# A change to a kernel

A Trainium2 kernel in Tile. Each change is traced through the code before it is run; then its result is given, and at the end why.

## The inputs

From the reference program:

~~~python
D_MODEL = 1024
BATCH = 1
SEQ = 512
DEPTH = 1
CHUNK = 128
RET_HEADS = 4
RET_DK = 128
RET_DV = 256
RET_QK_W = RET_HEADS * RET_DK
RET_V_W = RET_HEADS * RET_DV
SGU_GROUPS = 4
SGU_W = 1024
SGU_GW = SGU_W // SGU_GROUPS
D_FF = 2816
CONV_W = 3
ROPE_BASE = 10000.0
EPS = 1e-6
IN_SPLITS = (RET_QK_W, RET_QK_W, RET_V_W, RET_V_W, SGU_W, SGU_W, D_MODEL, D_MODEL)
IN_W = sum(IN_SPLITS)
HEAD_DIM = 64
A_HEADS = 8
A_KV_HEADS = 2
IDX_HEADS = 8
IDX_DIM = 64
TOPK_MAX = 256
B_HEADS = 8
B_KV_HEADS = 2
WINDOW = 128
Q_BLOCK = 128
D_FF_2 = 4 * D_MODEL
ROPE_THETA = 10000.0
RMS_EPS = 1e-6
LN_EPS = 1e-6
A_Q = A_HEADS * HEAD_DIM
A_KV = A_KV_HEADS * HEAD_DIM
IDX_Q = IDX_HEADS * IDX_DIM
B_Q = B_HEADS * HEAD_DIM
B_KV = B_KV_HEADS * HEAD_DIM
SPLIT_SIZES = (A_Q, A_KV, A_KV, IDX_Q, IDX_DIM, IDX_HEADS, B_Q, B_KV, B_KV, D_MODEL, D_MODEL)
D_IN = sum(SPLIT_SIZES)
_drawn_inputs = setup_inputs
def setup_inputs(seed=0):
    out = dict(first_inputs(seed))
    for name, value in second_inputs(seed + 1).items():
        if name != "x":
            out[name + "_2"] = value
    return out
def setup_inputs(seed=0):
    import zlib
    import numpy as np
    out = dict(_drawn_inputs(seed))
    spreads = {}
    factors = {'sgu_ln_b': 3.733,
     'b_spatial': 4.121,
     'conv_b': 3.042,
     'attn_norm_w_2': 8.0,
     'idx_k_norm_w_2': 8.0,
     'idx_k_norm_b_2': 8.0,
     'sinks_2': 41.012,
     'mlp_norm_w_2': 4.093,
     'final_norm_w_2': 8.05}
    for name, (base, spread) in spreads.items():
        noise = np.random.default_rng([zlib.crc32(name.encode()), seed]).standard_normal(out[name].shape)
        drawn = base * np.exp(spread * noise) if base else spread * noise
        out[name] = __import__('jax').numpy.asarray(drawn.astype(out[name].dtype))
    for name, factor in factors.items():
        out[name] = (out[name] * factor).astype(out[name].dtype)
    return out
~~~

## The kernel

This version passes the check below.

~~~python
from contextlib import ExitStack
import concourse.bass as bass
import concourse.tile as tile
from concourse import mybir
from concourse._compat import with_exitstack
F32 = mybir.dt.float32
F32R = mybir.dt.float32r
AF = mybir.ActivationFunctionType
ALU = mybir.AluOpType
AX = mybir.AxisListType
PSUM = bass.MemoryType.PSUM
P = 128
T = 512
NT = 4
D = 1024
KD = 8
EPS = 1e-6
FF1 = 2816
NEG = -3.0e38
CUT = -3.2e38
GONE = -3.4e38
MASKED = -1.0e30
NB_RAW = 3
NB_SPLIT = 5
LEAD = 3
LAG_N, LAG_T, LAG_V = 0.5, 1, 1
SWA_EVERY = 0.75
TOP_EVERY = 0.4
ATT_EVERY = 0.7
COLS = [
    ("sgu_ln_g", 8), ("sgu_ln_b", 8),
    ("conv_w0", 44), ("conv_w1", 44), ("conv_w2", 44), ("conv_b", 44),
]
COL_OFF = {}
_o = 0
for _n, _w in COLS:
    COL_OFF[_n] = _o
    _o += _w
NCOLS = _o
ROWS = [
    ("g_pre_mix", 1024), ("g_post_mix", 1024), ("g_pre_ffn", 1024), ("g_post_ffn", 1024),
    ("attn_norm_w_2", 1024), ("mlp_norm_w_2", 1024), ("final_norm_w_2", 1024), ("b_spatial", 512),
    ("idx_k_norm_w_2", 64), ("idx_k_norm_b_2", 64), ("sinks_2", 8), ("ret_decay_logit", 8),
]
ROW_OFF = {}
_o = 0
for _n, _w in ROWS:
    ROW_OFF[_n] = (_o, _w)
    _o += _w
NROWS = _o
class Weave:
    def __init__(self):
        self.tasks = []
        self.cur = 1.0
        self.inside = False
    def spawn(self, gen, lag=0):
        t = {"gen": gen, "cd": lag, "done": False}
        self.tasks.append(t)
        return t
    def run(self, gen):
        t = self.spawn(gen)
        self._step(t)
        if not self.inside:
            t["cd"] += self.cur
        return t
    def _step(self, t):
        try:
            t["cd"] += next(t["gen"])
        except StopIteration:
            t["done"] = True
            self.tasks.remove(t)
    def tick(self, w=1.0):
        self.inside = True
        for t in list(self.tasks):
            if t["done"]:
                continue
            t["cd"] -= w
            while t["cd"] <= 1e-6 and not t["done"]:
                self._step(t)
        self.inside = False
    def finish(self, ts):
        if isinstance(ts, dict):
            ts = [ts]
        while any(not t["done"] for t in ts):
            self.tick(0.5)
@with_exitstack
def tile_kernel(
    ctx: ExitStack,
    tc: tile.TileContext,
    x_in, cols_in, rows_in, wsp_in, tabs1_in, tabs2_in,
    w_in, w_ret_o, w_sgu_o, w_out, w_up, w_down,
    w_in_2, w_branch_a_2, w_branch_b_2, w_out_2, w_up_2, w_down_2,
    out,
):
    nc = tc.nc
    ctx.enter_context(tc.manual_schedule())
    const = ctx.enter_context(tc.tile_pool(name="const", bufs=1))
    gpool = ctx.enter_context(tc.tile_pool(name="gpool", bufs=2))
    small = ctx.enter_context(tc.tile_pool(name="small", bufs=48))
    big = ctx.enter_context(tc.tile_pool(name="big", bufs=13))
    wraw = ctx.enter_context(tc.tile_pool(name="wraw", bufs=NB_RAW))
    wsplit = ctx.enter_context(tc.tile_pool(name="wsplit", bufs=NB_SPLIT))
    tp = ctx.enter_context(tc.tile_pool(name="tp", bufs=3))
    tp2 = ctx.enter_context(tc.tile_pool(name="tp2", bufs=9))
    pp = ctx.enter_context(tc.tile_pool(name="pp", bufs=8, space=PSUM))
    wv = Weave()
    def bigt(shape, name, dt=F32):
        return big.tile(shape, dt, tag="big", name=name)
    def tmp(shape, name, dt=F32):
        return tp.tile(shape, dt, tag="t4", name=name)
    def tmp2(shape, name, dt=F32):
        return tp2.tile(shape, dt, tag="t2", name=name)
    def ps(name="ps"):
        return pp.tile([P, 512], F32, tag="ps", name=name)
    def sm(w, name):
        return small.tile([P, 16], F32, tag="sm", name=name)[:, :w]
    def split(hi, lo, src, eng=None):
        nc.scalar.activation(hi, src, AF.Copy)
        (eng or nc.vector).tensor_tensor(lo, src, hi.bitcast(F32), ALU.subtract)
    plan = []
    def a_units(src, c0, nf):
        return [(src, 0, KD, c0 + f * P, P) for f in range(nf)]
    def b_units(src, c0, ncol=512):
        nk = 1024 // ncol
        return [(src, k0, min(nk, KD - k0), c0, ncol) for k0 in range(0, KD, nk)]
    def down_units(src, K):
        return [(src, k0, 2, c * 512, 512) for k0 in range(0, K, 2) for c in range(2)]
    plan += a_units(w_in, 3072, 8)
    plan += b_units(w_in, 4096) + b_units(w_in, 4608)
    plan += b_units(w_in, 0) + b_units(w_in, 512)
    plan += a_units(w_sgu_o, 0, 8)
    plan += b_units(w_in, 1024) + b_units(w_in, 1536)
    plan += a_units(w_in, 2048, 8)
    plan += a_units(w_in, 6144, 8)
    plan += a_units(w_in, 5120, 8)
    plan += a_units(w_ret_o, 0, 8)
    plan += down_units(w_out, KD)
    for f in range(22):
        plan += a_units(w_up, f * P, 1) + a_units(w_up, FF1 + f * P, 1)
    plan += down_units(w_down, 22)
    plan += b_units(w_in_2, 768, 256) + b_units(w_in_2, 1024, 328)
    plan += b_units(w_in_2, 1352) + b_units(w_in_2, 1864, 256)
    plan += b_units(w_in_2, 0) + b_units(w_in_2, 512, 256)
    plan += a_units(w_in_2, 3144, 8)
    plan += [(w_branch_b_2, 0, 4, c * 256, 256) for c in range(4)]
    plan += a_units(w_in_2, 2120, 8)
    plan += [(w_branch_a_2, 0, 4, c * 256, 256) for c in range(4)]
    plan += down_units(w_out_2, KD)
    plan += a_units(w_up_2, 0, 32)
    plan += down_units(w_down_2, 32)
    class Stream:
        def __init__(self):
            self.raw, self.ready = {}, {}
            self.n_dma = self.n_hi = self.n_split = self.n_taken = self.n_done = 0
            self.eng = nc.vector
        def pump(self, limit=NB_RAW):
            while self.n_dma < len(plan) and self.n_dma - self.n_split < limit:
                src, k0, nk, c0, ncol = plan[self.n_dma]
                t = wraw.tile([P, nk, ncol], F32, tag="wr", name="wr")
                nc.sync.dma_start(
                    out=t,
                    in_=src[k0 * P:(k0 + nk) * P, c0:c0 + ncol].rearrange("(k p) n -> p k n", p=P))
                self.raw[self.n_dma] = t
                self.n_dma += 1
        def flush(self):
            while self.n_split < self.n_hi:
                i = self.n_split
                hi, lo = self.ready[i]
                self.eng.tensor_tensor(lo, self.raw.pop(i), hi.bitcast(F32), ALU.subtract)
                self.n_split += 1
                self.pump()
        def advance(self, lead):
            self.flush()
            while (self.n_hi < self.n_dma and self.n_hi - self.n_done < NB_SPLIT
                   and self.n_hi < self.n_taken + lead):
                _, _, nk, _, ncol = plan[self.n_hi]
                hi = wsplit.tile([P, nk, ncol], F32R, tag="wh", name="wh")
                lo = wsplit.tile([P, nk, ncol], F32R, tag="wl", name="wl")
                nc.scalar.activation(hi, self.raw[self.n_hi], AF.Copy)
                self.ready[self.n_hi] = (hi, lo)
                self.n_hi += 1
        def take(self, unit):
            assert plan[self.n_taken] == unit, (self.n_taken, plan[self.n_taken][1:], unit[1:])
            i = self.n_taken
            self.n_taken += 1
            if i >= self.n_hi:
                self.advance(0)
            if i >= self.n_split:
                self.flush()
            return self.ready.pop(i)
        def done(self, n=1):
            self.n_done += n
    W = Stream()
    def tick(w=1.0):
        W.advance(LEAD)
        wv.tick(w)
    def mm(q, lhs, rhs, start, stop):
        nc.tensor.matmul(q, lhs[0], rhs[0], start=start, stop=False)
        nc.tensor.matmul(q, lhs[0], rhs[1], start=False, stop=False)
        nc.tensor.matmul(q, lhs[1], rhs[0], start=False, stop=stop)
    class Act:
        def __init__(self, name, K):
            n = (K + 3) // 4
            self.hi = [bigt([P, 4, T], name + "h", F32R) for _ in range(n)]
            self.lo = [bigt([P, 4, T], name + "l", F32R) for _ in range(n)]
        def at(self, k, a, b):
            return self.hi[k // 4][:, k % 4, a:b], self.lo[k // 4][:, k % 4, a:b]
    def wslice(u, k, a, b):
        return u[0][:, k, a:b], u[1][:, k, a:b]
    def dense_a(units, act, evac, first=0, K=KD, pend=None):
        fi = 0
        held = []
        w = K / KD
        if pend:
            wv.finish(pend[:2])
        for un in units:
            u = W.take(un)
            for f in range(un[4] // P):
                q = ps()
                if len(held) < first:
                    wv.cur = w / 2
                    for k in range(K):
                        mm(q[:, :256], wslice(u, k, f * P, (f + 1) * P), act.at(k, 0, 256),
                           k == 0, k == K - 1)
                    held.append((u, q))
                    tick(w / 2)
                    if len(held) == first:
                        wv.finish(pend)
                        for u_, q_ in held:
                            for k in range(K):
                                mm(q_[:, 256:], wslice(u_, k, 0, P), act.at(k, 256, T),
                                   k == 0, k == K - 1)
                            W.done()
                            evac(fi, q_)
                            fi += 1
                            tick(w / 2)
                    continue
                wv.cur = 0.5
                for k in range(K):
                    mm(q, wslice(u, k, f * P, (f + 1) * P), act.at(k, 0, T), k == 0, k == K - 1)
                    if k == 3 and K == 8:
                        tick(0.5)
                if f == un[4] // P - 1:
                    W.done()
                evac(fi, q)
                fi += 1
                tick(0.5)
    def dense_b(units, act, evac):
        dense_bs([(units, evac)], act, [(0, 1, 2, 3)])
    def dense_bs(chunks, act, groups, pend=None):
        us = {}
        for gi, g in enumerate(groups):
            for ci, (units, evac) in enumerate(chunks):
                qs = {}
                for i, un in enumerate(units):
                    ncol = un[4]
                    if gi == 0:
                        us[ci, i] = W.take(un)
                    wv.cur = un[2] * max(ncol, 256) / 2048
                    for t in g:
                        if i == 0:
                            qs[t] = ps()
                            if pend:
                                wv.finish(pend[t])
                        for k in range(un[2]):
                            mm(qs[t][:, :ncol], act.at(un[1] + k, t * P, (t + 1) * P),
                               wslice(us[ci, i], k, 0, ncol), un[1] + k == 0, un[1] + k == KD - 1)
                        if i == len(units) - 1:
                            evac(t, qs[t])
                        if t % 2 == 1 and t != g[-1]:
                            tick(wv.cur)
                    if gi == len(groups) - 1:
                        W.done()
                    tick(wv.cur)
    def down(src, K, act_pair, finish):
        units = down_units(src, K)
        q2 = [[ps(), ps()] for _ in range(NT)]
        n = K // 2
        tail = []
        for kp in range(n):
            a = act_pair(kp)
            for c in range(2):
                u = W.take(units[2 * kp + c])
                if kp >= n - 2:
                    tail.append((kp, c, a, u))
                    continue
                for t in range(NT):
                    for k in range(2):
                        mm(q2[t][c], a(k, t * P, (t + 1) * P), wslice(u, k, 0, 512),
                           kp == 0 and k == 0, False)
                W.done()
                wv.cur = 1.0
                tick()
        for t in range(NT):
            for c in range(2):
                for kp, c_, a, u in tail:
                    if c_ != c:
                        continue
                    for k in range(2):
                        mm(q2[t][c], a(k, t * P, (t + 1) * P), wslice(u, k, 0, 512),
                           False, kp == n - 1 and k == 1)
                if t == NT - 1:
                    W.done(2)
                tick(0.5)
                wv.cur = 0
                finish(t, c, q2[t])
    def rows(name):
        o, w = ROW_OFF[name]
        return bass.AP(tensor=rows_in.tensor, offset=rows_in.offset + o, ap=[[0, P], [1, w]])
    def gload(name, eng=None):
        t = gpool.tile([P, D], F32, tag="g", name="g")
        (eng or nc.gpsimd).dma_start(out=t, in_=rows(name))
        nc.vector.tensor_scalar(t, t, 32.0, None, op0=ALU.mult)
        return t
    def col(name, i, n=1):
        o = COL_OFF[name] + i
        return cols[:, o:o + n]
    run = wv.run
    nhalf = const.tile([P, 1], F32, name="nhalf")
    nc.vector.memset(nhalf, -0.5)
    junk = const.tile([P, D], mybir.dt.bfloat16, name="junk")
    nc.scalar.activation(junk[:, 0:1], nhalf, AF.Gelu_apprx_tanh)
    x0 = [bigt([P, 2, D], "x0") for _ in range(2)]
    def load_x(t):
        nc.sync.dma_start(out=x0[t // 2][:, t % 2, :], in_=x_in[t * P:(t + 1) * P, :])
    load_x(0)
    g_pre = gload("g_pre_mix", nc.scalar)
    cols = const.tile([P, NCOLS], F32, name="cols")
    nc.scalar.dma_start(out=cols, in_=cols_in)
    load_x(1)
    W.pump(1)
    load_x(2)
    load_x(3)
    W.pump()
    wsp = const.tile([P, 512], F32, tag="wsp", name="wsp")
    nc.sync.dma_start(out=wsp, in_=wsp_in)
    tabs1 = const.tile([P, NT, 192], F32, tag="tabs", name="tabs1")
    nc.sync.dma_start(out=tabs1, in_=tabs1_in.rearrange("(t p) c -> p t c", p=P))
    dec = const.tile([P, 8], F32, name="dec")
    nc.sync.dma_start(out=dec, in_=rows("ret_decay_logit"))
    idxn = const.tile([P, 2, 64], F32, name="idxn")
    nc.sync.dma_start(out=idxn[:, 0, :], in_=rows("idx_k_norm_w_2"))
    nc.sync.dma_start(out=idxn[:, 1, :], in_=rows("idx_k_norm_b_2"))
    sinkb = const.tile([P, 8], F32, name="sinkb")
    nc.sync.dma_start(out=sinkb, in_=rows("sinks_2"))
    ident = const.tile([P, P], F32, name="ident")
    nc.gpsimd.memset(ident, 0.0)
    nc.gpsimd.affine_select(ident, ident, [[-1, P]], ALU.not_equal, 1.0, 0, 1)
    warm = ps()
    for _ in range(14):
        nc.tensor.transpose(warm[:, :P], ident, ident)
    ones = tmp2([P, P], "ones")
    nc.vector.memset(ones, 1.0)
    rb = tmp([P, 2, 512], "rb")
    nc.gpsimd.dma_start(out=rb[:, 1, :], in_=rows("b_spatial"))
    def rpow(src, eps, name):
        r = sm(1, name)
        nc.gpsimd.tensor_scalar(r, src, eps, None, op0=ALU.add)
        nc.gpsimd.tensor_tensor(r, r, nhalf, ALU.pow)
        return r
    def rms(xt):
        ss = sm(1, "ss")
        nc.scalar.activation(junk, xt, AF.Square, accum_out=ss)
        return rpow(ss, D * EPS, "rstd")
    def norm_T(t, xt, g, dst, lag=0.5):
        r = rms(xt)
        yield lag
        xn = tmp([P, D], "xn")
        nc.vector.scalar_tensor_tensor(xn, xt, r, g, ALU.mult, ALU.mult)
        yield lag
        for half in range(2):
            q = ps()
            for i in range(4):
                k = half * 4 + i
                nc.tensor.transpose(q[:, i * P:(i + 1) * P], xn[:, k * P:(k + 1) * P], ident)
            sl = slice(t * P, (t + 1) * P)
            split(dst.hi[half][:, :, sl], dst.lo[half][:, :, sl], q.rearrange("p (a b) -> p a b", a=4))
    def transposes(q, src, n):
        for i in range(n):
            nc.tensor.transpose(q[:, i * P:(i + 1) * P], src[:, i * P:(i + 1) * P], ident)
    def rope(q, dst, H, hf, cos, sin, grouped=False):
        n = H * 2 * hf
        v = q[:, :n].rearrange("p (h s c) -> p h s c", h=H, s=2)
        ta, tb = tmp2([P, n], "rope"), tmp2([P, n], "rope")
        a, b = (i.rearrange("p (h s c) -> p h s c", h=H, s=2) for i in (ta, tb))
        nc.vector.tensor_tensor(a, v, cos[:, None, None, :].to_broadcast([P, H, 2, hf]), ALU.mult)
        for s in range(2):
            nc.vector.tensor_tensor(
                b[:, :, s, :], v[:, :, 1 - s, :],
                sin[:, s, :][:, None, :].to_broadcast([P, H, hf]), ALU.mult)
        if grouped:
            a, b = (i.rearrange("p (g j c) -> p g j c", g=2, j=4) for i in (ta, tb))
            dst = dst.rearrange("p (j g) s c -> p g j (s c)", g=2)
        nc.gpsimd.tensor_tensor(dst, a, b, ALU.add)
    def post_norm(t, q, g):
        ss = sm(2, "ss2")
        nc.scalar.activation(junk[:, :512], q[0], AF.Square, accum_out=ss[:, 0:1])
        yield 99
        nc.scalar.activation(junk[:, :512], q[1], AF.Square, accum_out=ss[:, 1:2])
        s1 = sm(1, "ss1")
        nc.gpsimd.tensor_tensor(s1, ss[:, 0:1], ss[:, 1:2], ALU.add)
        r = rpow(s1, D * EPS, "rstd2")
        y = tmp([P, D], "y")
        for c in range(2):
            sl = slice(c * 512, (c + 1) * 512)
            nc.vector.scalar_tensor_tensor(y[:, sl], q[c], r, g[:, sl], ALU.mult, ALU.mult)
            eng = (nc.gpsimd, nc.vector)[c]
            eng.tensor_tensor(xrow(t)[:, sl], xrow(t)[:, sl], y[:, sl], ALU.add)
        yield 0.5
    def post_chain(norms, t, c, q, g, g_next, dst):
        if c == 0:
            def chain():
                yield from post_norm(t, q, g)
                yield from norm_T(t, xrow(t), g_next, dst)
            norms.append(run(chain()))
        else:
            norms[t]["cd"] = 0
            wv._step(norms[t])
            norms[t]["cd"] += wv.cur
    hT = Act("hT", KD)
    norms = [run(norm_T(t, x0[t // 2][:, t % 2, :], g_pre, hT)) for t in range(2)]
    W.advance(1)
    wv.finish(norms)
    W.advance(2)
    norms += [run(norm_T(t, x0[t // 2][:, t % 2, :], g_pre, hT)) for t in range(2, NT)]
    uT = [bigt([P, 4, T], "uT") for _ in range(2)]
    dense_a(a_units(w_in, 3072, 8), hT,
            lambda f, q: nc.scalar.activation(uT[f // 4][:, f % 4, :], q, AF.Gelu_apprx_tanh),
            first=4, pend=norms)
    z = [bigt([P, 2, D], "z") for _ in range(2)]
    znorms = []
    def zrow(t):
        return z[t // 2][:, t % 2, :]
    def z_norm(t):
        st = sm(12, "bn")
        for i in range(2):
            nc.vector.bn_stats(st[:, i * 6:(i + 1) * 6], zrow(t)[:, i * 512:(i + 1) * 512])
        mv = sm(2, "mv")
        nc.vector.bn_aggr(mv, st.rearrange("p (a b) -> p a b", a=2))
        r = rpow(mv[:, 1:2], EPS, "rz")
        yield 0.5
        nc.vector.tensor_scalar(zrow(t), zrow(t), mv[:, 0:1], r, op0=ALU.subtract, op1=ALU.mult)
    state = {}
    def sgu():
        q = ps()
        nc.tensor.matmul(q, ones, wsp, start=True, stop=True)
        nc.scalar.activation(rb[:, 0, :], q, AF.Copy)
        sguT = Act("sgu", 8)
        state["sgu"] = sguT
        ad = tmp([P, 8, P], "ad")
        for ci in range(8):
            g = ci // 2
            nc.vector.scalar_tensor_tensor(
                ad[:, ci, :], rb[:, 0, g * P:(g + 1) * P], col("sgu_ln_b", ci),
                rb[:, 1, g * P:(g + 1) * P], ALU.mult, ALU.add)
        yield 9.5
        wv.finish(znorms)
        ys = []
        def sp(ci):
            split(sguT.hi[ci // 4][:, ci % 4, :], sguT.lo[ci // 4][:, ci % 4, :], ys[ci])
        for ci in range(8):
            g = ci // 2
            q = ps()
            for n in range(NT):
                nc.tensor.matmul(
                    q[:, n * P:(n + 1) * P], zrow(n)[:, ci * P:(ci + 1) * P], wsp[:, g * P:(g + 1) * P],
                    start=True, stop=True)
            y = tmp2([P, T], "sg")
            nc.vector.scalar_tensor_tensor(
                y.rearrange("p (a b) -> p a b", a=4), q.rearrange("p (a b) -> p a b", a=4),
                col("sgu_ln_g", ci), ad[:, ci, :][:, None, :].to_broadcast([P, 4, P]),
                ALU.mult, ALU.add)
            nc.gpsimd.tensor_tensor(y, uT[ci // 4][:, ci % 4, :], y, ALU.mult)
            ys.append(y)
            yield 0.5
            if ci:
                sp(ci - 1)
        sp(7)
    sgu_task = run(sgu())
    for c in range(2):
        def ev(t, q, c=c):
            nc.scalar.activation(zrow(t)[:, c * 512:(c + 1) * 512], q, AF.Gelu_apprx_tanh)
            if c == 1:
                znorms.append(run(z_norm(t)))
        dense_b(b_units(w_in, 4096 + c * 512), hT, ev)
    lg = const.tile([P, 8], F32, name="lg")
    dd = None
    def log_gamma():
        na = sm(8, "d1")
        nc.vector.tensor_scalar(na, dec, -1.0, None, op0=ALU.mult)
        nc.vector.tensor_tensor(na, na, dec, ALU.min)
        e = sm(8, "d2")
        nc.scalar.activation(e, na, AF.Exp)
        s = sm(8, "d3")
        nc.vector.tensor_scalar(s, e, 2.0, None, op0=ALU.add)
        nc.vector.reciprocal(s, s)
        nc.vector.tensor_tensor(s, s, e, ALU.mult)
        s2 = sm(8, "d4")
        nc.vector.tensor_tensor(s2, s, s, ALU.mult)
        p = sm(8, "d5")
        nc.vector.tensor_scalar(p, s2, 1.0 / 17, None, op0=ALU.mult)
        for n in (15, 13, 11, 9, 7, 5, 3):
            nc.vector.scalar_tensor_tensor(p, p, 1.0 / n, s2, ALU.add, ALU.mult)
        nc.vector.scalar_tensor_tensor(p, p, 1.0, s, ALU.add, ALU.mult)
        nc.vector.tensor_scalar(lg, dec, 0.0, None, op0=ALU.min)
        nc.vector.scalar_tensor_tensor(lg, p, -2.0, lg, ALU.mult, ALU.add)
    def decay(hd):
        dd = tmp([P, 896], "dd")
        nc.gpsimd.iota(dd, [[1, 896]], base=-384, channel_multiplier=-1,
                       allow_small_or_imprecise_dtypes=True)
        a = tmp([P, 896], "arg")
        nc.vector.tensor_scalar(a, dd, 0.0, lg[:, 4 + hd:5 + hd], op0=ALU.min, op1=ALU.mult)
        nc.vector.tensor_scalar(dd, dd, 0.0, lg[:, hd:hd + 1], op0=ALU.max, op1=ALU.mult)
        nc.vector.tensor_tensor(a, dd, a, ALU.subtract)
        nc.scalar.activation(a, a, AF.Exp)
        return a
    qT = bigt([P, 4, T], "qT")
    def ret_rope(q, t, dst):
        tb = tmp2([P, 4, 2, 64], "rq")
        rope(q, tb, 4, 64, tabs1[:, t, 0:64], tabs1[:, t, 64:192].rearrange("p (s c) -> p s c", s=2))
        yield 1
        q2 = ps()
        transposes(q2, tb.rearrange("p h s c -> p (h s c)"), 4)
        nc.scalar.activation(
            dst[:, :, t * P:(t + 1) * P], q2.rearrange("p (a b) -> p a b", a=4), AF.Copy)
    ropes = []
    dense_b(b_units(w_in, 0), hT, lambda t, q: ropes.append(run(ret_rope(q, t, qT))))
    kT = bigt([P, 4, T], "kT")
    dense_b(b_units(w_in, 512), hT, lambda t, q: ropes.append(run(ret_rope(q, t, kT))))
    wv.finish(sgu_task)
    sguT = state["sgu"]
    M = [bigt([P, 4, T], "M") for _ in range(2)]
    def m(f):
        return M[f // 4][:, f % 4, :]
    dense_a(a_units(w_sgu_o, 0, 8), sguT, lambda f, q: nc.vector.tensor_copy(m(f), q))
    v = [bigt([P, 2, D], "v") for _ in range(2)]
    for c in range(2):
        dense_b(b_units(w_in, 1024 + c * 512), hT,
                lambda t, q, c=c: nc.scalar.activation(
                    v[t // 2][:, t % 2, c * 512:(c + 1) * 512], q, AF.Copy))
    wv.finish(ropes)
    gT = [bigt([P, 4, T], "gT") for _ in range(2)]
    def gt(f):
        return gT[f // 4][:, f % 4, :]
    log_gamma()
    dense_a(a_units(w_in, 2048, 8), hT, lambda f, q: nc.scalar.activation(gt(f), q, AF.Silu))
    def retention(hd):
        U = decay(hd)
        yield 1
        sT = [tmp2([P, T], "sT") for _ in range(4)]
        for mc in range(4):
            q = ps()
            nc.tensor.matmul(q, kT[:, hd, mc * P:(mc + 1) * P], qT[:, hd, :], start=True, stop=True)
            o = 384 - 128 * mc
            nc.vector.scalar_tensor_tensor(
                sT[mc], q, float(P) ** -0.5, U[:, o:o + T], ALU.mult, ALU.mult)
        yield 1
        qs, rs, mvs = [], [], []
        for n2 in range(2):
            q = ps()
            for j in range(2):
                n = n2 * 2 + j
                for mc in range(4):
                    nc.tensor.matmul(
                        q[:, j * 256:(j + 1) * 256], sT[mc][:, n * P:(n + 1) * P],
                        v[mc // 2][:, mc % 2, hd * 256:(hd + 1) * 256], start=(mc == 0), stop=(mc == 3))
            for j in range(2):
                qq = q[:, j * 256:(j + 1) * 256]
                st = sm(6, "bnr")
                nc.vector.bn_stats(st, qq)
                mv = sm(2, "mvr")
                nc.vector.bn_aggr(mv, st[:, None, :])
                qs.append(qq)
                mvs.append(mv)
                rs.append(rpow(mv[:, 1:2], EPS, "rr"))
        yield 1
        ob = [tmp2([P, 2, 256], "ob") for _ in range(2)]
        for n in range(4):
            nc.vector.tensor_scalar(ob[n // 2][:, n % 2, :], qs[n], mvs[n][:, 0:1], rs[n],
                                    op0=ALU.subtract, op1=ALU.mult)
        yield 1
        for c in range(2):
            q = ps()
            for n in range(NT):
                nc.tensor.transpose(q[:, n * P:(n + 1) * P], ob[n // 2][:, n % 2, c * P:(c + 1) * P], ident)
            f = hd * 2 + c
            nc.vector.tensor_tensor(gt(f), q, gt(f), ALU.mult)
    rets = [wv.spawn(retention(hd), lag=1 + 3 * hd) for hd in range(4)]
    def ev(f, q):
        s = tmp2([P, T], "sig")
        nc.scalar.activation(s, q, AF.Sigmoid)
        nc.gpsimd.tensor_tensor(m(f), m(f), s, ALU.mult)
    dense_a(a_units(w_in, 6144, 8), hT, ev)
    aT = [bigt([P, 4, T], "aT")]
    dense_a(a_units(w_in, 5120, 4), hT,
            lambda f, q: nc.scalar.activation(aT[0][:, f, :], q, AF.Sigmoid))
    wv.finish(rets)
    aT.append(bigt([P, 4, T], "aT"))
    oT_ = Act("osT", 8)
    def os_split(f):
        split(oT_.hi[f // 4][:, f % 4, :], oT_.lo[f // 4][:, f % 4, :], gt(f))
    def ev(f, q):
        nc.scalar.activation(aT[1][:, f, :], q, AF.Sigmoid)
        os_split(2 * f)
        os_split(2 * f + 1)
    dense_a(a_units(w_in, 5120 + 512, 4), hT, ev)
    mT = Act("mT", 8)
    def ev(f, q):
        a = aT[f // 4][:, f % 4, :]
        nc.vector.tensor_tensor(a, a, q, ALU.mult)
        nc.vector.tensor_tensor(a, m(f), a, ALU.add)
        split(mT.hi[f // 4][:, f % 4, :], mT.lo[f // 4][:, f % 4, :], a)
    g_post = gload("g_post_mix")
    g_ffn = gload("g_pre_ffn")
    dense_a(a_units(w_ret_o, 0, 8), oT_, ev)
    xs = [bigt([P, 2, D], "xs") for _ in range(2)]
    def xrow(t):
        return xs[t // 2][:, t % 2, :]
    for t in range(NT):
        nc.gpsimd.dma_start(out=xrow(t), in_=x_in[t * P:(t + 1) * P, :])
    h2T = Act("h2T", KD)
    norms = []
    def fin(t, c, q2):
        post_chain(norms, t, c, q2, g_post, g_ffn, h2T)
    down(w_out, KD, lambda kp: lambda k, a, b: mT.at(2 * kp + k, a, b), fin)
    def lazy(get, n):
        made = {}
        def make(kp):
            if kp < n and kp not in made:
                s = bigt([P, 2, 2, T], "ls", F32R)
                for k in range(2):
                    split(s[:, 0, k, :], s[:, 1, k, :], get(2 * kp + k))
                made[kp] = lambda k, a, b: (s[:, 0, k, a:b], s[:, 1, k, a:b])
        def pair(kp):
            make(kp)
            make(kp + 1)
            return made[kp]
        pair.make = make
        return pair
    act = [bigt([P, 4, T], "act") for _ in range(6)]
    hid = {}
    lz = lazy(lambda k: act[k // 4][:, k % 4, :], 11)
    def conv(f, q):
        fa, side = f // 2, f % 2
        if side == 0:
            hid[fa] = [tmp2([P, T], "hid") for _ in range(2)]
        o = hid[fa][side]
        f = fa + 22 * side
        nc.scalar.activation(o, q, AF.Identity, bias=col("conv_b", f), scale=col("conv_w1", f))
        nc.vector.scalar_tensor_tensor(
            o[:, 1:], q[:, :T - 1], col("conv_w0", f), o[:, 1:], ALU.mult, ALU.add)
        nc.vector.scalar_tensor_tensor(
            o[:, :T - 1], q[:, 1:], col("conv_w2", f), o[:, :T - 1], ALU.mult, ALU.add)
        if side == 1:
            a, b = hid.pop(fa)
            nc.scalar.activation(a, a, AF.Gelu_apprx_tanh)
            nc.gpsimd.tensor_tensor(act[fa // 4][:, fa % 4, :], a, b, ALU.mult)
            if fa == 18:
                lz.make(0)
    units = []
    for f in range(22):
        units += a_units(w_up, f * P, 1) + a_units(w_up, FF1 + f * P, 1)
    dense_a(units, h2T, conv, first=4, pend=norms)
    g_post1 = gload("g_post_ffn")
    g_att = gload("attn_norm_w_2")
    state = {}
    norms = []
    def fin(t, c, q2):
        if t == 0 and c == 0:
            state["hT2"] = Act("hT2", KD)
        post_chain(norms, t, c, q2, g_post1, g_att, state["hT2"])
    down(w_down, 22, lz, fin)
    hT2 = state["hT2"]
    tabs2 = const.tile([P, NT, 96], F32, tag="tabs", name="tabs2")
    nc.gpsimd.dma_start(out=tabs2, in_=tabs2_in.rearrange("(t p) c -> p t c", p=P))
    causal = const.tile([P, P], F32, name="causal")
    nc.gpsimd.memset(causal, 0.0)
    nc.gpsimd.affine_select(causal, causal, [[-1, P]], ALU.is_ge, NEG, 0, 1)
    band = const.tile([P, 256], F32, name="band")
    nc.gpsimd.memset(band, 0.0)
    nc.gpsimd.affine_select(band, band, [[-1, 256]], ALU.is_ge, MASKED, 128, 1)
    nc.gpsimd.affine_select(band, band, [[1, 256]], ALU.is_gt, MASKED, 0, -1)
    iqT, bqT, aqT = None, None, None
    keys = gpool.tile([P, 2, T], F32, tag="g", name="keys")
    ikT, bkT = keys[:, 0, :], keys[:, 1, :]
    vb = gpool.tile([P, NT, P], F32, tag="g", name="vb")
    wk_t = bigt([P, 2048], "work")
    work = wk_t[:, 0:1152]
    akT = wk_t[:, 1152:1664]
    iw = wk_t[:, 1664:1696].rearrange("p (t c) -> p t c", t=NT)
    va = const.tile([P, NT, P], F32, tag="wsp", name="va")
    vab = [va, vb]
    woff = [None, 0, 256, 640]
    def cs(t):
        return tabs2[:, t, 0:32], tabs2[:, t, 32:96].rearrange("p (s c) -> p s c", s=2)
    def q_rope(q, t, dst, scale, grouped):
        n = dst.shape[1]
        tb = tmp2([P, 2 * n, 2, 32], "rq2")
        cos, sin = cs(t)
        rope(q, tb, 2 * n, 32, cos, sin, grouped)
        yield 1
        q2 = ps()
        transposes(q2, tb.rearrange("p h s c -> p (h s c)"), n)
        nc.scalar.activation(
            dst[:, :, t * P:(t + 1) * P], q2[:, :n * P].rearrange("p (a b) -> p a b", a=n), AF.Copy,
            scale=scale)
    def kv(q, t, dst, vdst):
        nc.scalar.activation(vdst[:, t, :], q[:, P:2 * P], AF.Copy)
        tb = tmp2([P, 2, 2, 32], "rk2")
        cos, sin = cs(t)
        rope(q, tb, 2, 32, cos, sin)
        yield 1
        q2 = ps()
        transposes(q2, tb.rearrange("p h s c -> p (h s c)"), 1)
        nc.vector.tensor_copy(dst[:, t * P:(t + 1) * P], q2[:, :P])
    def ikw(q, t):
        nc.vector.tensor_scalar(iw[:, t, :], q[:, 64:72], (8.0 ** -0.5) * (64.0 ** -0.5), None, op0=ALU.mult)
        st = sm(6, "bnr")
        nc.vector.bn_stats(st, q[:, :64])
        mv = sm(2, "mvr")
        nc.vector.bn_aggr(mv, st[:, None, :])
        r = rpow(mv[:, 1:2], EPS, "rr")
        kk = tmp2([P, 5, 64], "ik")
        nc.vector.tensor_scalar(kk[:, 0, :], q[:, :64], mv[:, 0:1], r, op0=ALU.subtract, op1=ALU.mult)
        nc.vector.tensor_tensor(kk[:, 0, :], kk[:, 0, :], idxn[:, 0, :], ALU.mult)
        nc.vector.tensor_tensor(kk[:, 0, :], kk[:, 0, :], idxn[:, 1, :], ALU.add)
        cos, sin = cs(t)
        v = kk[:, 0, :].rearrange("p (s c) -> p s c", s=2)
        a = kk[:, 1, :].rearrange("p (s c) -> p s c", s=2)
        b = kk[:, 2, :].rearrange("p (s c) -> p s c", s=2)
        nc.vector.tensor_tensor(a, v, cos[:, None, :].to_broadcast([P, 2, 32]), ALU.mult)
        for s in range(2):
            nc.vector.tensor_tensor(b[:, s, :], v[:, 1 - s, :], sin[:, s, :], ALU.mult)
        nc.vector.tensor_tensor(
            kk[:, 3:5, :], kk[:, 1:2, :].to_broadcast([P, 2, 64]),
            kk[:, 2:3, :].to_broadcast([P, 2, 64]), ALU.add)
        yield 2
        q2 = ps()
        transposes(q2, kk[:, 3:5, :].rearrange("p a b -> p (a b)"), 1)
        nc.vector.tensor_copy(ikT[:, t * P:(t + 1) * P], q2[:, :P])
    def indexer(t):
        n = (t + 1) * P
        d = t * P
        wk = work[:, woff[t]:woff[t] + n]
        for hd in range(8):
            q = ps()
            lo = (hd % 2) * 64
            nc.tensor.matmul(q[:, :n], iqT[lo:lo + 64, hd // 2, t * P:(t + 1) * P], ikT[lo:lo + 64, :n],
                             start=True, stop=True)
            s = tmp2([P, T], "relu")
            nc.scalar.activation(s[:, :n], q[:, :n], AF.Relu)
            wt = iw[:, t, hd:hd + 1]
            if hd == 0:
                nc.vector.tensor_scalar(wk[:, :d], s[:, :d], wt, None, op0=ALU.mult)
                nc.vector.scalar_tensor_tensor(wk[:, d:], s[:, d:n], wt, causal, ALU.mult, ALU.add)
            else:
                nc.vector.scalar_tensor_tensor(wk, s[:, :n], wt, wk, ALU.mult, ALU.add)
            if hd % 2 == 1:
                yield 0.5
    kept = {0}
    def top_keys(t):
        wk = work[:, woff[t]:woff[t] + (t + 1) * P]
        for rnd in range(16):
            m8 = sm(8, "m8")
            nc.vector.max(m8, wk)
            nc.vector.match_replace(wk, m8, wk, GONE)
            yield TOP_EVERY
        nc.vector.tensor_scalar(wk, wk, CUT, MASKED, op0=ALU.is_gt, op1=ALU.mult)
        kept.add(t)
    def attend(br, t, j, put):
        g = j // 2
        qT, kT = ((aqT, akT), (bqT, bkT))[br]
        k0 = 0 if br == 0 else max(0, t - 1)
        nk = t + 1 - k0
        n = nk * P
        if br == 0:
            mask = band[:, P:] if t == 0 else work[:, woff[t]:woff[t] + n]
        else:
            mask = band[:, 256 - n:]
        if n > 256:
            pr = [tmp2([P, T], "pr") for _ in range(2)]
        else:
            pp_ = tmp2([P, 2, 256], "pr")
            pr = [pp_[:, i, :] for i in range(2)]
        mx = sm(2, "mx")
        for i in range(2):
            hd = 2 * j + i
            q = ps()
            lo = (hd // 4) * 64
            nc.tensor.matmul(q[:, :n], qT[lo:lo + 64, hd % 4, t * P:(t + 1) * P],
                             kT[lo:lo + 64, k0 * P:k0 * P + n], start=True, stop=True)
            nc.vector.tensor_tensor_reduce(
                pr[i][:, :n], q[:, :n], mask, 1.0, -3.0e38, ALU.add, ALU.max, mx[:, i:i + 1])
        if br == 1:
            nc.vector.tensor_tensor(mx, mx, sinkb[:, 2 * j:2 * j + 2], ALU.max)
        nm = sm(2, "nm")
        nc.vector.tensor_scalar(nm, mx, -1.0, None, op0=ALU.mult)
        sums = sm(2, "sums")
        for i in range(2):
            nc.scalar.activation(pr[i][:, :n], pr[i][:, :n], AF.Exp, bias=nm[:, i:i + 1],
                                 accum_out=sums[:, i:i + 1])
        if br == 1:
            es = sm(2, "es")
            nc.vector.tensor_tensor(es, sinkb[:, 2 * j:2 * j + 2], nm, ALU.add)
            nc.scalar.activation(es, es, AF.Exp)
        yield LAG_N
        if br == 1:
            nc.vector.tensor_tensor(sums, sums, es, ALU.add)
        rs = sm(2, "rs")
        nc.vector.reciprocal(rs, sums)
        for i in range(2):
            nc.scalar.activation(pr[i][:, :n], pr[i][:, :n], AF.Copy, scale=rs[:, i:i + 1])
        yield LAG_T
        pT = {}
        for b0 in range(0, nk, 2):
            nb = min(2, nk - b0)
            q = ps()
            for b in range(nb):
                for i in range(2):
                    s = (b * 2 + i) * P
                    nc.tensor.transpose(q[:, s:s + P], pr[i][:, (b0 + b) * P:(b0 + b + 1) * P], ident)
            o = tmp2([P, 2, 2, P], "pT")
            nc.scalar.activation(o[:, :nb].rearrange("p b i t -> p (b i t)"), q[:, :nb * 2 * P], AF.Copy)
            for b in range(nb):
                pT[b0 + b] = o[:, b]
        yield LAG_V
        q = ps()
        for i in range(2):
            for b in range(nk):
                nc.tensor.matmul(q[i * 64:(i + 1) * 64, :P], vab[br][:, k0 + b, g * 64:(g + 1) * 64],
                                 pT[b][:, i, :], start=(b == 0), stop=(b == nk - 1))
        put(j, t * P, (t + 1) * P, q[:, :P])
    class Branch:
        def __init__(self):
            self.hi, self.lo = bigt([P, 4, T], "obh", F32R), bigt([P, 4, T], "obl", F32R)
        def at(self, k, a, b):
            return self.hi[:, k, a:b], self.lo[:, k, a:b]
    def stagger(gens, every, ready=None):
        live = []
        for i, g_ in enumerate(gens):
            while ready and not ready(i):
                yield 0.5
            live.append(run(g_))
            yield every
        while any(not t["done"] for t in live):
            yield 0.5
    done = {"iq": [], "ik": [], "bq": [], "bk": [], "aq": [], "ak": []}
    iqT = bigt([P, 4, T], "iqT")
    def ev0(t, q):
        done["iq"].append(run(q_rope(q, t, iqT[:, 0:2, :], 1.0, False)))
    def ev1(t, q):
        done["iq"].append(run(q_rope(q, t, iqT[:, 2:4, :], 1.0, False)))
        done["ik"].append(run(ikw(q[:, 256:], t)))
    dense_bs([(b_units(w_in_2, 768, 256), ev0), (b_units(w_in_2, 1024, 328), ev1)], hT2,
             [(0, 1), (2, 3)], norms)
    bqT = bigt([P, 4, T], "bqT")
    def are(*names):
        return all(t["done"] for n in names for t in done[n])
    def index_all():
        while not are("iq", "ik"):
            yield 0.5
        for t in range(1, NT):
            yield from indexer(t)
        for t in range(1, NT):
            yield from top_keys(t)
    idx_task = wv.spawn(index_all())
    W.eng = nc.gpsimd
    dense_b(b_units(w_in_2, 1352), hT2,
            lambda t, q: done["bq"].append(run(q_rope(q, t, bqT, 0.125, True))))
    dense_b(b_units(w_in_2, 1864, 256), hT2,
            lambda t, q: done["bk"].append(run(kv(q, t, bkT, vab[1]))))
    aqT = bigt([P, 4, T], "aqT")
    wv.finish(done["bk"])
    ob = Branch()
    swa = wv.spawn(stagger(
        [attend(1, t, j, lambda j, a, b, q: split(ob.hi[:, j, a:b], ob.lo[:, j, a:b], q))
         for j in range(4) for t in range(NT)], SWA_EVERY))
    dense_b(b_units(w_in_2, 0), hT2,
            lambda t, q: done["aq"].append(run(q_rope(q, t, aqT, 0.125, True))))
    dense_b(b_units(w_in_2, 512, 256), hT2,
            lambda t, q: done["ak"].append(run(kv(q, t, akT, vab[0]))))
    def br_units(src):
        return [(src, 0, 4, c * 256, 256) for c in range(4)]
    Y = [bigt([P, 4, T], "Y") for _ in range(2)]
    def y(f):
        return Y[f // 4][:, f % 4, :]
    def gate(dst):
        def ev(f, q):
            nc.scalar.activation(dst[f // 4][:, f % 4, :], q, AF.Copy)
            if f % 4 == 3:
                nc.scalar.activation(dst[f // 4], dst[f // 4], AF.Sigmoid)
        return ev
    dense_a(a_units(w_in_2, 3144, 8), hT2, gate(Y))
    wv.finish([swa])
    oaT = bigt([P, 4, T], "oaT")
    att = wv.spawn(stagger(
        [attend(0, t, j, lambda j, a, b, q: nc.vector.tensor_copy(oaT[:, j, a:b], q))
         for t in range(NT) for j in range(4)], ATT_EVERY, lambda i: are("aq", "ak") and i // 4 in kept))
    dense_a(br_units(w_branch_b_2), ob, lambda f, q: nc.vector.tensor_tensor(y(f), y(f), q, ALU.mult), K=4)
    Ya = [bigt([P, 4, T], "Ya") for _ in range(2)]
    def ya(f):
        return Ya[f // 4][:, f % 4, :]
    dense_a(a_units(w_in_2, 2120, 8), hT2, gate(Ya))
    W.eng = nc.vector
    wv.finish([att, idx_task])
    oa = Branch()
    for j in range(4):
        split(oa.hi[:, j, :], oa.lo[:, j, :], oaT[:, j, :])
    state = {}
    def ev(f, q):
        if f % 4 == 0:
            state[f // 4] = bigt([P, 4, T], "mh", F32R), bigt([P, 4, T], "ml", F32R)
        nc.vector.tensor_tensor(ya(f), ya(f), q, ALU.mult)
        nc.gpsimd.tensor_tensor(ya(f), ya(f), y(f), ALU.add)
        h_, l_ = state[f // 4]
        split(h_[:, f % 4, :], l_[:, f % 4, :], ya(f))
    g_mlp = gload("mlp_norm_w_2")
    g_fin = gload("final_norm_w_2")
    dense_a(br_units(w_branch_a_2), oa, ev, K=4)
    def mix_pair(kp):
        h_, l_ = state[kp // 2]
        o = 2 * (kp % 2)
        return lambda k, a, b: (h_[:, o + k, a:b], l_[:, o + k, a:b])
    h3T = Act("h3T", KD)
    norms = []
    def fin(t, c, q2):
        sl = slice(c * 512, (c + 1) * 512)
        nc.vector.tensor_tensor(xrow(t)[:, sl], xrow(t)[:, sl], q2[c], ALU.add)
        if c:
            norms.append(run(norm_T(t, xrow(t), g_mlp, h3T)))
    down(w_out_2, KD, mix_pair, fin)
    u2 = []
    def u2at(k):
        return u2[k // 4][:, k % 4, :] if k < 28 else u2[7 + k - 28]
    def relu2(f, q):
        if f < 28 and f % 4 == 0:
            u2.append(bigt([P, 4, T], "u2"))
        elif f >= 28:
            u2.append(tmp2([P, T], "u2"))
        s = tmp2([P, T], "r2")
        nc.scalar.activation(s, q, AF.Relu)
        (nc.vector if f % 2 else nc.gpsimd).tensor_tensor(u2at(f), s, s, ALU.mult)
    dense_a(a_units(w_up_2, 0, 32), h3T, relu2, first=4, pend=norms)
    ssq = {}
    def fin(t, c, q2):
        sl = slice(c * 512, (c + 1) * 512)
        xt = xrow(t)[:, sl]
        if c == 0:
            ssq[t] = sm(2, "ss2")
        ss = ssq[t]
        nc.vector.tensor_tensor(xt, xt, q2[c], ALU.add)
        nc.scalar.activation(junk[:, :512], xt, AF.Square, accum_out=ss[:, c:c + 1])
        if c == 0:
            return
        s1 = sm(1, "ss1")
        nc.gpsimd.tensor_tensor(s1, ss[:, 0:1], ss[:, 1:2], ALU.add)
        r = rpow(s1, D * EPS, "rstd")
        o = tmp([P, D], "o")
        for c in range(2):
            sl = slice(c * 512, (c + 1) * 512)
            nc.vector.scalar_tensor_tensor(o[:, sl], xrow(t)[:, sl], r, g_fin[:, sl], ALU.mult, ALU.mult)
            (nc.sync, nc.scalar)[c].dma_start(out=out[t * P:(t + 1) * P, sl], in_=o[:, sl])
    down(w_down_2, 32, lazy(u2at, 16), fin)
_WEIGHTS = ["w_in", "w_ret_o", "w_sgu_o", "w_out", "w_up", "w_down",
            "w_in_2", "w_branch_a_2", "w_branch_b_2", "w_out_2", "w_up_2", "w_down_2"]
def _tables(dim):
    import numpy as np
    half = dim // 2
    inv = np.float32(1.0) / (np.float32(10000.0) ** (np.arange(half, dtype=np.float32) / np.float32(half)))
    ang = np.arange(T, dtype=np.float32)[:, None] * inv.astype(np.float32)[None, :]
    c, s = np.cos(ang).astype(np.float32), np.sin(ang).astype(np.float32)
    return np.ascontiguousarray(np.concatenate([c, -s, s], axis=1))
def kernel(**inputs):
    import numpy as np
    import concourse.bacc as _bacc
    import concourse.tile as _tile
    from concourse.bass_utils import run_bass_kernel_spmd as _run
    a = {k: np.asarray(v) for k, v in inputs.items()}
    a["conv_w0"], a["conv_w1"], a["conv_w2"] = a["conv_w"][0], a["conv_w"][1], a["conv_w"][2]
    cols = np.concatenate([a[n].reshape(w, P).T for n, w in COLS], axis=1)
    rows = np.concatenate([a[n].reshape(1, -1) for n, w in ROWS], axis=1)
    wsp = a["w_spatial"].transpose(2, 0, 1).reshape(P, 512)
    feed = [("x", a["x"].reshape(T, D)), ("cols", cols), ("rows", rows), ("wsp", wsp),
            ("tabs1", _tables(128)), ("tabs2", _tables(64))]
    for n in _WEIGHTS:
        w = a[n]
        feed.append((n, w.reshape(w.shape[-2:])))
    nc = _bacc.Bacc("TRN2", target_bir_lowering=False, num_devices=1)
    arrays, args = {}, []
    for name, v in feed:
        v = np.ascontiguousarray(v)
        arrays[f"in_{name}_dram"] = v
        args.append(nc.dram_tensor(f"in_{name}_dram", v.shape, mybir.dt.from_np(v.dtype),
                                   kind="ExternalInput").ap())
    args.append(nc.dram_tensor("out_0_dram", (T, D), mybir.dt.float32, kind="ExternalOutput").ap())
    with _tile.TileContext(nc) as tc:
        tile_kernel(tc, *args)
    r = _run(nc, [arrays], core_ids=[0])
    return r.results[0]["out_0_dram"].reshape(1, T, D)
~~~

## The check

Each version is built for the chip and then run in the instruction-level simulator with its race detector on. The run must end, and the outputs must be finite and agree with the reference within bounds. A version can fail by a data race, a semaphore race, a deadlock, NaN or inf, wrong values, a read of memory that it has not written, or a refusal by the build. The simulator fills memory that was never written with NaN and refuses most reads of bytes that still belong to an earlier tile. Tile gives a tile its slot at its first write; tiles of one tag take their slots in the order in which the code first writes them, while other ready work may be reordered; a deadlock over slots is found when the kernel is built.

## Change 1, to the kernel above

~~~diff
--- before.py
+++ after.py
@@ -23,7 +23,7 @@
 NB_RAW = 3
 NB_SPLIT = 5
 LEAD = 3
-LAG_N, LAG_T, LAG_V = 0.5, 1, 1
+LAG_N, LAG_T, LAG_V, LAG_O = 0.5, 1, 1, 0.5
 SWA_EVERY = 0.75
 TOP_EVERY = 0.4
 ATT_EVERY = 0.7
@@ -808,8 +808,6 @@
             nc.vector.tensor_tensor(sums, sums, es, ALU.add)
         rs = sm(2, "rs")
         nc.vector.reciprocal(rs, sums)
-        for i in range(2):
-            nc.scalar.activation(pr[i][:, :n], pr[i][:, :n], AF.Copy, scale=rs[:, i:i + 1])
         yield LAG_T
         pT = {}
         for b0 in range(0, nk, 2):
@@ -827,8 +825,15 @@
         q = ps()
         for i in range(2):
             for b in range(nk):
-                nc.tensor.matmul(q[i * 64:(i + 1) * 64, :P], vab[br][:, k0 + b, g * 64:(g + 1) * 64],
-                                 pT[b][:, i, :], start=(b == 0), stop=(b == nk - 1))
+                nc.tensor.matmul(q[:, i * 64:(i + 1) * 64], pT[b][:, i, :],
+                                 vab[br][:, k0 + b, g * 64:(g + 1) * 64], start=(b == 0), stop=(b == nk - 1))
+        o = pr[0][:, :P]
+        nc.vector.tensor_tensor(
+            o.rearrange("p (i c) -> p i c", i=2), q[:, :P].rearrange("p (i c) -> p i c", i=2),
+            rs[:, :, None].to_broadcast([P, 2, 64]), ALU.mult)
+        yield LAG_O
+        q = ps()
+        nc.tensor.transpose(q[:, :P], o, ident)
         put(j, t * P, (t + 1) * P, q[:, :P])
     class Branch:
         def __init__(self):
~~~

### Trace

1. The hunks, in order.
   - The constants line adds `LAG_O = 0.5`.
   - In `attend`, the loop scaling `pr[i][:, :n]` by `rs` goes; `pr` (tag t2) now holds raw exponentials and `rs` (tag sm) stays unread there.
   - The last segment swaps the matmul operands, so the output is `q[:, i*64:(i+1)*64]` (tag ps). It then writes `o = pr[0][:, :P]` scaled by `rs`, yields `LAG_O`, takes a second `ps()`, transposes `o` and calls `put`.

2. Shapes. `pT[b][:, i, :]` is 128 keys by 128 queries, and `vab[br][:, k0 + b, g*64:(g+1)*64]` is 128 keys by 64. The Trainium skill's TensorE page gives `lhsT.T @ rhs`, so the output is queries by 64. Two heads fill columns 0..127 of all 128 partitions. `pT` is F32 and so are `va` and `vb`; none of the new operands mixes types. The transpose of `o` gives rows i*64+c by queries, which is the layout of the old `q[i * 64:(i + 1) * 64, :P]`. `put` therefore sees the same rows for j.

3. Scaling. Before, p/sum was multiplied by v; now p·v is multiplied by 1/sum. `rs` is [P, 2], with queries on partitions, as are the rows of the new `q`. Index i selects column i of `rs` and block i of `q` in `(i c)` with i=2, c=64. Exponentials are at most 1 because `mx` is the row maximum (raised to the sink in branch 1). The row that attains the maximum or the sink keeps the sum away from zero. `sums` still adds `es` before the reciprocal. Values agree up to rounding.

4. Do the two accumulation groups in one bank spoil each other? The loop is i outside, b inside. For t=3, i=0 runs b=0..3 with start at b=0 and stop at b=3, and only then does i=1 issue start. The PSUM page of the Trainium skill states that a start clears written bits over the bank and quadrants but leaves data. Group 0 is finished when group 1's start clears the bits, and its columns 0..63 are not written again. MATMULs complete in program order. Closed.

5. Is the new multiply legal? One input is PSUM `q`, the other is SBUF `rs` broadcast with step 0, and the output is SBUF F32. One PSUM tensor input is within the VectorE rule. `o` is 128 columns of `pr[0]`: for n > 256 `pr[0]` is [P, 512], otherwise [P, 256], and even n=128 (t=0) lies inside. All columns of `o` are written before the transpose.

6. Overwriting `pr[0]`: the `nc.tensor.transpose` calls over `pr[i]` read it earlier, and the matmuls depend on `pT`, copied from those transposes. The write-after-read is also a dependency Tile tracks on the tile. The `o` transpose reads after the VectorE write, again tracked. The semaphores are generated, so the removed ACT scaling takes no handwritten wait with it. The first `q` is read by VectorE before release; the second is another ps tile, so no bank is shared while live.

7. Slots of t2 are the real question: `pr[0]` used to end at the transposes and now lasts to the final one. Does a cycle close on nine slots? Segments of an attend started at tick s (0.5 each) run at s, s+1, s+3, s+5, s+6. `pr[0]` lives s..s+6, `pr[1]` s..s+3, the `pT` tiles s+3..s+5.

8. Branch 1 beside the ropes. `SWA_EVERY` 0.75 gives starts at ticks 0, 1, 2, 4, 5, 7, 8, 10. The last unit of the `aq` dense_b issues ropes for t=2, 3 after tick 6. VectorE could stall at the rope temporaries with three earlier `rq2` tiles and two scratch tiles: 5. Attends 2, 4 and 5 each hold one `pr` tile: 8. Attend 1 already has `o` written, so PE frees its tile at tick 7; the `pT` of attend 2 is freed by PE matmuls at tick 7. 8 of 9 fits. At tick 10 (`ak`): 5 for ropes, attends 7, 8, 10 hold three `pr`, attend 7 one `pT`: 9 of 9. Tight, but no cycle.

9. Branch 0, t=2 and 3, two `pr` and two `pT` each. Counted from a start at `cd` 0, `ATT_EVERY` 0.7 gives starts 0, 2, 3, 5, 6, 7, 9, 10. At tick 7: attends 7 and 6 hold 2 each, 5 holds 2, and 3 and 2 hold `pr[0]` plus two `pT` each: 12. The old text reached 10 here (7, 6, 5 at two; 3 and 2 at two `pT`), so a count above nine already relied on releases coming later in the text. The four `pT` are released by PE matmuls that need nothing from the stalled VectorE write, leaving 8 of 9.

10. At tick 10: attends 10 and 9 hold 2 each, 7 holds 2, 6 holds 3, and 5 holds 3, of which two `pT` are freed by its PE matmuls. That is 10, and `pr[1]` of attend 7 is freed by PE transposes in the same tick, whose inputs ACT finished earlier: 9 of 9. PE needs about five ps banks to get there (the new scores, attend 5's output, two transposes) plus one or two dense ones, under eight. The PE queue first meets an `o` not yet written only at the following tick. No cycle found, though the margin is nil.

11. Other pools. `rs` now lives about four ticks longer; about five attends at four or five small tiles each are at most about 25 of 48. One extra ps per attend is released at once by `put`: `vector.tensor_copy` for branch 0, `split` for branch 1, whose ACT and VectorE reads both finish. `wv.finish([swa])` and `wv.finish([att, idx_task])` still wait for the extra segment, since `stagger` polls `done`; so `ob` and `oaT` are complete before use.

12. Weighing: values, banks and orderings close on every schedule. The riskiest access is `o` in `pr[0]`, which stretches a t2 tile; steps 8 to 10 leave it within nine slots because PE can release the `pT` and `pr[1]` tiles without VectorE. A slot deadlock remains possible if the scheduling is less generous than this count. The forecast is a pass.

Verdict before the run: it passes the check (chance of passing: 75 in 100).

### Result

The version deadlocked.

~~~text
DeadlockException: Deadlock detected!
Tile pr_9253 (needed by I-9260, InstCustomDveAnt from kernel.py::792) is waiting for a slot of tag 't2' of pool 'tp2' (bufs=9); all of that tag's slots are held by pT_9225, pT_9232, pr_9024, pr_9069, pr_9150, pr_9151, pr_9203, pr_9204, pr_9252.
Tile wr_9369 (needed by I-9370, InstDMACopy from kernel.py::160) is waiting for a slot of tag 'wr' (without tag= or offset=, a tile's tag is its name) of pool 'wraw' (bufs=3); all of that tag's slots are held by wr_9119, wr_9201, wr_9290.
If the tiles on a line above must be live at the same time, raise bufs= for their tag or give some of them another tag.
  line 1001, in kernel: with _tile.TileContext(nc) as tc:
~~~

## Why change 1 failed

Another version passed the same check. Against the failing version:

~~~diff
--- before.py
+++ after.py
@@ -827,7 +827,7 @@
             for b in range(nk):
                 nc.tensor.matmul(q[:, i * 64:(i + 1) * 64], pT[b][:, i, :],
                                  vab[br][:, k0 + b, g * 64:(g + 1) * 64], start=(b == 0), stop=(b == nk - 1))
-        o = pr[0][:, :P]
+        o = pT[0][:, 0, :]
         nc.vector.tensor_tensor(
             o.rearrange("p (i c) -> p i c", i=2), q[:, :P].rearrange("p (i c) -> p i c", i=2),
             rs[:, :, None].to_broadcast([P, 2, 64]), ALU.mult)
~~~

The rule comes from the message: tag `t2` has `bufs=9`, and all nine are held. Number the attends by their start ticks in the trace's step 9.

The new attend 7 is refused its second tile `pr_9253`, needed by I-9260. The id pattern likely reads: `pr_9252` is attend 7; `pr_9203`, `pr_9204` attend 6; `pr_9150`, `pr_9151` attend 5; `pr_9069`, `pT_9225`, `pT_9232` attend 3; `pr_9024` attend 2. That is nine, and the tenth closes the cycle.

`stagger` starts the new attend before the older attends take their step in that tick. VectorE therefore holds I-9260 ahead of attend 2's multiply into `o = pr[0][:, :P]`. At the next tick `nc.tensor.transpose(q[:, :P], o, ident)` of attend 2 precedes attend 3's value matmuls on PE. It waits for that multiply, so both `pT` of attend 3 stay held too. The `wr` line is likely a consequence.

The repair, `o = pT[0][:, 0, :]`, lets `pr[0]` go at the transposes. The count becomes 2+2+2+2+1 = 9, which fits. It is a cure: the value matmuls have read `pT[0]` before the multiply that depends on their result overwrites it.

On a chip. The build stops while the instructions are being ordered, so no program exists and nothing reaches a chip.

The trace in hindsight. Step 9 is the false one: "The four `pT` are released by PE matmuls that need nothing from the stalled VectorE write, leaving 8 of 9." Only attend 2's value matmuls are due at tick 7. Attend 3's fall at tick 8, where the older attend 2 steps first and puts its new transpose of `o` on PE. That transpose needs the multiply stalled behind I-9260. So 12 minus 2 is 10, against nine slots.

Step 10 wrote the clue, "The PE queue first meets an `o` not yet written only at the following tick", without applying it to step 9's count. `for t in list(self.tasks)` and the order of `live.append(run(g_))` showed the order before the run. Step 9's remark that the old text also passed nine missed what protected it: there `pr` ended at the transposes, and no PE instruction of an attend after its own value matmuls waited for VectorE, so attend 2's two `pT` brought the old 10 down to 8. Step 12 repeats the error. No other step was found to change the result.

To carry over. When a change keeps a pooled tile alive across a VectorE write and a later PE read, list both engines' orders at the tick of the fullest pool. Under `manual_schedule`, count a slot that PE releases as free only if its releasing instruction stands ahead of any PE instruction that waits for the stalled VectorE one.
